# A change to a kernel

A Trainium2 kernel in raw Bass. Each change is traced through the code before it is run; then its result is given, and at the end why.

## The inputs

From the reference program:

~~~python
D_MODEL = 1024
BATCH = 1
SEQ = 256
DEPTH = 2
DEC_BATCH = 8
DEC_SEQ = 8
PAST_LEN = 1024
PAGE_SIZE = 128
N_MIXERS = 2
N_GDN_LAYERS = (DEPTH + 1) // 2
N_NSA_LAYERS = DEPTH // 2
RMS_EPS = 1e-6
GDN_QK_HEADS = 8
GDN_V_HEADS = 16
GDN_DK = 128
GDN_DV = 128
GDN_QK_DIM = GDN_QK_HEADS * GDN_DK
GDN_V_DIM = GDN_V_HEADS * GDN_DV
GDN_CONV_CH = 2 * GDN_QK_DIM + GDN_V_DIM
GDN_CONV_W = 4
GDN_CHUNK = 64
GDN_PROJ = GDN_CONV_CH + GDN_V_DIM + 2 * GDN_V_HEADS
NSA_HEADS = 16
NSA_KV_GROUPS = 4
NSA_GROUP_SIZE = NSA_HEADS // NSA_KV_GROUPS
NSA_DH = 64
NSA_Q_DIM = NSA_HEADS * NSA_DH
NSA_KV_DIM = NSA_KV_GROUPS * NSA_DH
NSA_N_KV = 6
NSA_N_GATES = 3
NSA_PROJ = NSA_Q_DIM + NSA_N_KV * NSA_KV_DIM + NSA_N_GATES * NSA_HEADS
CMP_STRIDE = 16
CMP_LEN = 2 * CMP_STRIDE
CMP_HIDDEN = 256
SEL_BLOCK = 64
SEL_TOPN = 8
WINDOW = 512
NSA_Q_BLOCK = 64
NEG_INF = -1e30
FORCE_SCORE = 1e9
D_FF = 2816
FFN_CONV_W = 3
kernel_name = "hybrid_gdn_nsa_convffn_step"
~~~

The reference program's inputs, by name, type and shape:

~~~text
x_prompt: float32 [1, 256, 1024]
x_sample: float32 [8, 8, 1024]
cache_nsa_kv: float32 [1, 80, 128, 4, 4, 64]
cache_nsa_win: float32 [1, 8, 512, 2, 4, 64]
state_gdn_s: float32 [1, 8, 16, 128, 128]
state_gdn_conv: float32 [1, 8, 3, 4096]
state_ffn_conv: float32 [2, 8, 2, 2816]
page_table: int32 [8, 8]
gdn_norm: float32 [1, 1024]
gdn_w_in: float32 [1, 1024, 6176]
gdn_conv_w: float32 [1, 4, 4096]
gdn_a_log: float32 [1, 16]
gdn_dt_bias: float32 [1, 16]
gdn_out_norm: float32 [1, 128]
gdn_w_out: float32 [1, 2048, 1024]
nsa_norm: float32 [1, 1024]
nsa_w_in: float32 [1, 1024, 2608]
nsa_cmp_pe: float32 [1, 2, 32, 64]
nsa_cmp_w1: float32 [1, 2, 32, 64, 256]
nsa_cmp_w2: float32 [1, 2, 256, 64]
nsa_w_out: float32 [1, 1024, 1024]
ffn_norm: float32 [2, 1024]
ffn_w_up: float32 [2, 1024, 5632]
ffn_conv_w: float32 [2, 3, 2816]
ffn_w_down: float32 [2, 2816, 1024]
final_norm: float32 [1024]
~~~

## The kernel

This version passes the check below. Parts that the changes do not touch are left out, as marked.

~~~python
from contextlib import ExitStack
import numpy as np
import concourse.bass as bass
from concourse import mybir
ALU = mybir.AluOpType
ACT = mybir.ActivationFunctionType
F32 = mybir.dt.float32
F32R = mybir.dt.float32r
I32 = mybir.dt.int32
AX = mybir.AxisListType
P = 128
D = 1024
KD = D // P
TP, NB, TQ = 256, 8, 8
# ... lines 15 to 17 left out
QKH, VH, DK = 8, 16, 128
# ... lines 19 to 27 left out
HEADS, GROUPS, DH = 16, 4, 64
REP = HEADS // GROUPS
Q_DIM = HEADS * DH
KV_DIM = GROUPS * DH
# ... lines 32 to 34 left out
WIN = 512
# ... lines 36 to 39 left out
PCMP = PSUB - 1
# ... lines 41 to 131 left out
class Steps:
    def __init__(self, sem, order, loop, lag):
        self.sem, self.order, self.at, self.first = sem, order, 0, len(order) if lag else 1 if loop else 0
        self.index = {name: n for n, name in enumerate(order)}
        assert len(self.index) == len(order)
    def step(self, name):
        assert self.order[self.at] == name, (name, self.order[self.at])
        self.at = (self.at + 1) % len(self.order)
        return 1
    def count(self, name, it=0):
        return it * len(self.order) + self.index[name] + 1 + self.first
    def all_before(self, it, extra=0):
# ... lines 144 to 162 left out
def build(nc, ins, outs, where, base_cols):
    ctx = ExitStack()
    with ctx:
        def sem(name):
            return ctx.enter_context(nc.semaphore(name))
        def steps(name, order, loop=False, lag=False):
            return Steps(sem(name), order, loop, lag)
# ... lines 170 to 174 left out
        psum = ctx.enter_context(nc.psum_tensor("psum", [P, 8, 512], F32))
# ... lines 176 to 293 left out
        def norm_stage(name, which, low=None, low_rounded=None, units=None):
# ... lines 295 to 298 left out
            def act(eng):
# ... lines 300 to 304 left out
                if low:
                    for k in range(KD):
                        eng.wait_ge(dve_steps.sem, dve_steps.count(f"scaled{k}"))
                        eng.copy(hT_rounded[:, k, :], low(k)).then_inc(x_hi, 1)
# ... lines 309 to 336 left out
        def stream(sp, name, source):
# ... lines 338 to 343 left out
            first = 1 if w0 == 0 else 0
# ... lines 345 to 356 left out
        def high_part(act, name, i, j, kn, free=False):
# ... lines 358 to 362 left out
            act.copy(dst[:, 0:kn * P], slot(w)[:, 0:kn * P]).then_inc(hi_done, 1)
# ... lines 364 to 384 left out
        def one(ap):
            return ap.rearrange("p o t -> p (o t)")
# ... lines 387 to 447 left out
        core = space.at
# ... lines 449 to 483 left out
        def act_gdn_in(act):
            act.sem_inc(rows_copied, 1)
# ... lines 486 to 488 left out
            def copy_rows(g):
                act.wait_ge(tails_turned, g + 1)
                act.copy(conv_rows[:, 1024 * g:1024 * g + 1024].rearrange("p (a b) -> p a b", a=2), psum[0:27, 4:6, :]).then_inc(rows_copied, 1)
            act.wait_ge(small_in, 16 * 4)
            act.copy(w_ab_hi, w_ab).then_inc(ab_split, 1)
# ... lines 494 to 547 left out
        ea = space.take(1, parts=VH)
# ... lines 549 to 556 left out
        def act_gates(act):
# ... lines 558 to 567 left out
            act.activation(ea, a_log, ACT.Exp).then_inc(act_steps.sem, act_steps.step("ea"))
# ... lines 569 to 577 left out
        def dve_gates(dve):
# ... lines 579 to 589 left out
            dve.wait_ge(act_steps.sem, act_steps.count("ea"))
            dve.tensor_tensor(gx[3], gx[3], gx[2], ALU.add).then_inc(dve_steps.sem, dve_steps.step("soft"))
            dve.wait_ge(dve_steps.sem, dve_steps.count("soft"))
            dve.tensor_scalar(gx[3], gx[3], ea, -1.0, ALU.mult, ALU.mult).then_inc(dve_steps.sem, dve_steps.step("g"))
# ... lines 594 to 661 left out
        both = lambda names: [f"{x}{h}" for x in names for h in range(2)]
# ... lines 663 to 699 left out
        def sp_compress(sp):
# ... lines 701 to 711 left out
            def store_pair(g, v):
                i = 2 * g + v
                for h in range(2):
                    sp.wait_ge(S5["dve"].sem, S5["dve"].count(f"snew{h}", i))
                    sp.dma_start(new[bass.ds(2 * i + h, 1)].rearrange("o k b v -> (o k) b v"), hd[h]["S0"]).then_inc(state_out, 16)
                    sp.dma_start(first[bass.ds(2 * i + h, 1)].rearrange("o k v -> (o k) v"), hd[h]["S"][:, 1, :]).then_inc(state_out, 16)
                sp.wait_ge(C["act"].sem, C["act"].count("s", i))
                if v == 0:
                    sp.dma_start(ck_dram[:, :, bass.ds(NC2 * g, NC2)], ck_stage).then_inc(cmp_out[0], 16)
                else:
                    sp.dma_start(cv_dram[:, bass.ds(2 * g, 2), :], cv_stage).then_inc(cmp_out[1], 16)
# ... lines 723 to 726 left out
            first = outs["gdn_s_prompt"].rearrange("l b h k v -> (l b h) k v")
# ... lines 728 to 805 left out
        def pe_core(pe):
            pe.sem_inc(S5["pe"].sem, S5["pe"].first)
            pe.sem_inc(C["pe"].sem, C["pe"].first)
# ... lines 809 to 813 left out
        def pe_core_pair(pe, i, v):
# ... lines 815 to 900 left out
            for h in range(2):
                d = hd[h]
                pe.wait_ge(dve_steps.sem, dve_steps.count(f"vn0{h}", i))
                pe.wait_ge(act_steps.sem, act_steps.count(f"qs{h}", i))
# ... lines 905 to 909 left out
                pe.matmul(psum[:, B_BANK[h], P:2 * P], kS[:, P:2 * P], d["S"][:, 0, :], start=True, stop=True).then_inc(pe_steps.sem, pe_steps.step(f"ks1{h}"))
# ... lines 911 to 939 left out
        def act_core(act):
            act.sem_inc(S5["act"].sem, 1)
            act.sem_inc(C["act"].sem, 1)
            act.sem_inc(state_out, 16)
            act.sem_inc(cmp_out[0], 16)
            act.sem_inc(cmp_out[1], 16)
            act.wait_ge(bias_pe, 1)
            act.copy(pe_bias, psum[:, 4, 0:4]).then_inc(bias_act, 1)
# ... lines 948 to 951 left out
        def act_core_pair(act, g, i, v):
# ... lines 953 to 955 left out
            act.copy(kS[:, 0:T], one(qkv[:, bass.ds(QKH + i, 1), :])).then_inc(act_steps.sem, act_steps.step("k"))
            act.copy(qS, one(qkv[:, bass.ds(i, 1), :])).then_inc(act_steps.sem, act_steps.step("q"))
            act.wait_ge(S5["pool"].sem, S5["pool"].count("spread1", i - 1))
            act.wait_ge(pe_steps.sem, pe_steps.all_before(i))
            for h in range(2):
                act.copy(hd[h]["v"][:, 0:T], one(qkv[:, bass.ds(2 * QKH + 2 * i + h, 1), :])).then_inc(act_steps.sem, act_steps.step(f"v{h}"))
            act.wait_ge(pe_steps.sem, pe_steps.count("ktok", i))
            act.copy(ktok, psum[:, B_BANK[1], 0:W3].rearrange("p (u c) -> p u c", u=3)).then_inc(act_steps.sem, act_steps.step("ktok"))
# ... lines 964 to 979 left out
            for h in range(2):
                act.wait_ge(pe_steps.sem, pe_steps.count(f"vtok{h}", i))
                for u in range(3):
                    r = P if u < 2 else TS
                    last = act.activation(hd[h]["R"][0:r, u, :], psum[0:r, A_BANK[h], u * P:(u + 1) * P], ACT.Copy,
                                          scale=gtok[0:r, u, C_B, bass.ds(2 * i + h, 1)])
                last.then_inc(act_steps.sem, act_steps.step(f"r{h}"))
            for h in range(2):
                act.wait_ge(pe_steps.sem, pe_steps.count(f"ks{h}", i))
                act.activation(hd[h]["vn"][TS:P, 2, :], psum[TS:P, B_BANK[h], 3 * P:4 * P], ACT.Copy,
                               scale=gtok[TS:P, 2, C_N, bass.ds(2 * i + h, 1)]).then_inc(act_steps.sem, act_steps.step(f"qs{h}"))
            copy_turned_rows(act, i, 6)
            copy_turned_rows(act, i, 7)
            for h in range(2):
                act.wait_ge(pe_steps.sem, pe_steps.count(f"o{h}", i))
                act.copy(one(o_heads[:, bass.ds(2 * i + h, 1), :]), psum[:, A_BANK[h], 0:T]).then_inc(act_steps.sem, act_steps.step(f"o{h}"))
# ... lines 996 to 998 left out
        def dve_core(dve):
            dve_steps, pe_steps, act_steps, pool_steps = S5["dve"], S5["pe"], S5["act"], S5["pool"]
            dve.sem_inc(dve_steps.sem, dve_steps.first)
# ... lines 1002 to 1008 left out
            col = lambda parts, u, c, i, h: gtok[0:parts, u, c, bass.ds(2 * i + h, 1)]
            with dve.Fori(0, QKH) as i:
                for h in range(2):
                    dve.wait_ge(pe_steps.sem, pe_steps.all_before(i))
                    dve.tensor_scalar(row_src[h], rows4[:, 0:2, :], ident[0:VH, bass.ds(2 * i + h, 1)], None, ALU.mult).then_inc(dve_steps.sem, dve_steps.step(f"row{h}"))
# ... lines 1014 to 1080 left out
                    dve.tensor_copy(hd[h]["S"][:, 0, :], psum[:, B_BANK[h], 0:P]).then_inc(dve_steps.sem, dve_steps.step(f"s1{h}"))
# ... lines 1082 to 1092 left out
                    dve.scalar_tensor_tensor(out=hd[h]["S"][:, 1, :], in0=hd[h]["S"][:, 0, :], scalar=hd[h]["egc"][:, TP - 1:TP],
                                                    in1=psum[:, B_BANK[h], 3 * P:4 * P], op0=ALU.mult, op1=ALU.add).then_inc(dve_steps.sem, dve_steps.step(f"s2{h}"))
# ... lines 1095 to 1099 left out
        def pool_core(pool):
            pool.sem_inc(S5["pool"].sem, S5["pool"].first)
# ... lines 1102 to 1107 left out
        def pool_core_pair(pool, g, i, v):
# ... lines 1109 to 1111 left out
            for h in range(2):
                pool.dma_start(hd[h]["S0"], st[bass.ds(2 * i + h, 1)].rearrange("o k b v -> (o k) b v")).then_inc(state_in, 16)
# ... lines 1114 to 1130 left out
        S6 = dict(pe=steps("gate_norm_pe", [f"sum{g}" for g in range(8)] + [f"wide{j}" for j in range(VH)]),
                  act=steps("gate_norm_act", [f"sq{g}" for g in range(8)] + ["root"]),
                  dve=steps("gate_norm_dve", [f"gated{g}" for g in range(4)] + ["inv"] + [f"out{j}" for j in range(VH)]))
        o_hi = rounded("gated_high", o_heads)
        o_lo = rounded("gated_low", z)
        def act_gate_norm(act):
# ... lines 1137 to 1142 left out
            for u in range(2):
                high_part(act, "gdn_out", 0, u, VH, free=True)
            for j in range(VH):
                act.wait_ge(S6["dve"].sem, S6["dve"].count(f"out{j}"))
                act.copy(o_hi[:, j, :], z[:, j, :]).then_inc(x_hi, 1)
# ... lines 1148 to 1185 left out
        def pe_add(pe, name, high, low, kn, from_tile=None):
            w0, n = UNITS[name]
            pe.wait_ge(x_lo, split_count(name) if from_tile is None else SPLITS[name][0] + from_tile)
# ... lines 1189 to 1194 left out
        def ffn_stage(l):
# ... lines 1196 to 1211 left out
            tap_done = steps(f"ffn{l}_first_tap", [f"tap{u}" for u in range(NFT)])
            silu_done = steps(f"ffn{l}_silu", [f"silu{u}" for u in range(NFT)])
            conv_done = steps(f"ffn{l}_conv", [x for u in range(NFT) for x in conv_steps(f"{u}", FP)])
            def tile(sl, k, lane):
                return sl[:, 0:KD * 256].rearrange("p (k g n) -> p k g n", k=KD, g=2)[:, k, lane, :]
            def source(n, sl):
                v = ins["ffn_w_up"][l].rearrange("(k p) (g n) -> p k g n", p=P, g=2)
                dst = sl[:, 0:KD * 256].rearrange("p (k g n) -> p k g n", k=KD, g=2)
                return [(dst[:, :, g, :], v[:, :, g, bass.ds(n * P, P)]) for g in range(2)]
# ... lines 1221 to 1245 left out
            def act(eng):
                eng.sem_inc(rows_copied, 1)
# ... lines 1248 to 1252 left out
                def hidden_high(u):
                    eng.wait_ge(lane_free[1], multiplied(u))
                    eng.copy(hidden_hi[:, u, :], hid[:, u, :]).then_inc(x_hi, 1)
                def copy_rows(g, n):
                    eng.wait_ge(tails_turned, g + 1)
                    eng.copy(rows[:, 512 * g:512 * g + n * P], psum[0:nt, 4, 0:n * P]).then_inc(rows_copied, 1)
                for u in range(NFT):
# ... lines 1260 to 1268 left out
                    if u + 2 < NFT:
                        high_part(eng, up, 0, u + 2, KD * 2, free=True)
                    elif u + 2 == NFT:
                        high_part(eng, down, 0, 0, NFT, free=True)
# ... lines 1273 to 1281 left out
                high_part(eng, down, 0, 1, NFT, free=True)
# ... lines 1283 to 1327 left out
        def nsa_stages():
# ... lines 1329 to 1339 left out
            cv = space.take(NB, KV_DIM, parts=NCMP)
            ckT_p = space.take(2, PCMP)
            cv_p = space.take(KV_DIM, parts=PCMP)
# ... lines 1343 to 1349 left out
            qT = space.take(8, T)
            kvT = space.take(12, T)
            rows_s = space.take(NKV * KV_DIM, parts=TS)
            after_rows_s = space.at
            rows_p = space.take(2, NKV * KV_DIM)
# ... lines 1355 to 1362 left out
            K_SEL, V_SEL, K_WIN, V_WIN = (slice(x * KV_DIM, (x + 1) * KV_DIM) for x in (2, 3, 4, 5))
# ... lines 1364 to 1387 left out
            def act_in(act):
                act.wait_ge(wg_in, 16)
                act.copy(w_gate_hi, w_gate).then_inc(gate_split, 1)
                for n in range(10):
                    for l in range(2):
                        act.wait_ge(tile_done[l], product_count("nsa_in", n // 4, n % 4, l))
                        if l == 0 and n + 2 < 10:
                            high_part(act, "nsa_in", 0, n + 2, KD * 2, free=True)
                        src = bank("nsa_in", n % 4, l)[:, 0:T]
                        if n < 4:
                            ins_ = act.activation(qT[:, 2 * n + l, :], src, ACT.Copy, scale=float(DH) ** -0.5)
                        else:
                            ins_ = act.copy(kvT[:, 2 * (n - 4) + l, :], src)
# ... lines 1401 to 1404 left out
            def pool_in(pool):
                pool.dma_start(w_gate, ins["nsa_w_in"][0].rearrange("(k p) n -> p k n", p=P)[:, :, Q_DIM + NKV * KV_DIM:]).then_inc(wg_in, 16)
# ... lines 1407 to 1411 left out
                pool.tensor_tensor(w_gate_lo, w_gate, w_gate_hi, ALU.subtract).then_inc(gate_split, 1)
                pool.wait_ge(att_in, 64)
            space.at = work
            w1_again = [space.take(16, CHID, off=ring_at + 2 * SLOT), space.take(16, CHID)]
            sub = space.take(2, 8, 4 * PSUB)
            after_sub = space.at
# ... lines 1418 to 1435 stand in the diff
                     dve=steps("rows_dve", ["g0", "g2", "g4", "g6", "g8", "den", "gate", "gtok", "gwide", "gpick", "gsum"]
                               + [f"sub{n}" for n in range(8)] + ["k", "v"]),
                     act=steps("rows_act", ["g1", "g3", "g5", "g7", "gexp"] + [f"sub{n}" for n in range(8)] + ["hk", "hv"]))
            same_q = table("same_q")
            def rows_dst(tb, rows, q):
                return (rows_p[:, tb, 512 * q:512 * (q + 1)] if tb < 2 else rows_s[:, 512 * q:512 * (q + 1)])
# ... lines 1442 to 1482 left out
            def sub_copies(eng, kind):
                n = 0
                for kv in range(2):
                    for g in range(4):
                        for s2 in range(2):
                            if s2 == (kind == "act"):
                                src = kvT[64 * (g % 2):64 * (g % 2) + DH, 2 * kv + g // 2, 0:TP].rearrange("p (n m s) -> p m n s", m=8, s=2)[:, :, :, s2]
                                dst = sub[64 * s2:64 * s2 + DH, kv, :, g * PSUB:(g + 1) * PSUB]
                                (eng.tensor_copy if kind == "dve" else eng.copy)(dst, src).then_inc(R[kind].sem, R[kind].step(f"sub{n}"))
                                n += 1
            def act_rows(act):
                act_steps, pe_steps = R["act"], R["pe"]
                for n, (tb, rows, q) in enumerate(groups):
                    if n % 2:
                        act.wait_ge(pe_steps.sem, pe_steps.count(f"g{n}"))
                        act.copy(rows_dst(tb, rows, q), psum[0:rows, n % 4, :]).then_inc(act_steps.sem, act_steps.step(f"g{n}"))
# ... lines 1499 to 1507 left out
            def dve_rows(dve):
# ... lines 1509 to 1536 left out
                dve.tensor_copy(cv_p, psum[0:PCMP, 1, 0:KV_DIM]).then_inc(dve_steps.sem, dve_steps.step("v"))
            def pool_rows(pool):
# ... lines 1539 to 1544 left out
                pool.dma_start(kvp, rows_p[:, :, 0:4 * KV_DIM]).then_inc(stored, 16)
                pool.dma_start(wp, rows_p[:, :, 4 * KV_DIM:]).then_inc(stored, 16)
                pool.dma_start(outs["kv_rows_sample"].rearrange("l b q c g d -> (l b q) (c g d)"), rows_s[:, 0:4 * KV_DIM]).then_inc(stored, 16)
                for b in range(NB):
                    pool.dma_start(outs["win_sample"][0, b].rearrange("w c g d -> w (c g d)")[WIN - TQ:, :],
                                   rows_s[b * TQ:(b + 1) * TQ, 4 * KV_DIM:]).then_inc(stored, 16)
                n_stored[0] += 11
                load_keys(pool, 0)
# ... lines 1553 to 1555 left out
            qs, s0, s1, p1 = space.take(TP), space.take(2, 2, P), space.take(2, 2, TP), space.take(2, 4 * P)
            assert space.at <= cut
            space.at = idle_at + KD * T
            p0, sc_p, mx_p, sm_p, c_p = space.take(2, 2 * P), space.take(2, 2 * PCMP), space.take(2, 6), space.take(2, 6), space.take(2, 6)
            assert space.at <= ring_at
            gate_pairs = one(w_gate)[:, 0:96].rearrange("p (h x) -> p h x", h=2)
            mixed_parts = one(w_gate)[:, 96:96 + 3 * DH]
            ck_now = one(gate_pick)[:, 0:2 * NCMP].rearrange("p (a b) -> p a b", a=2)
            cv_now = one(gate_wide)[0:NCMP, 0:KV_DIM]
# ... lines 1565 to 1570 left out
            pc = space.take(2, 2 * P, off=xpg_at + 2 * WIN + 64, parts=PCMP)
            assert xpg_at + 2 * WIN + 64 + 4 * P <= xpg_at + 2 * (GP + TP + NB * (GP + TQ)) * 2 + 8 * 27
            space.at = work
            v_sel = space.take(NPG, KV_DIM)
            v_win = space.take(WIN // P, KV_DIM)
# ... lines 1576 to 1585 left out
            cmpe = space.take(FREE_BLKS, FREE_BLKS)
            pTn = space.take(2 * P, parts=TS)
            o_wide = space.take(P)
            o_s = o_wide[:, 0:DH]
            assert space.at <= size
            A = dict(pe=steps("ahead_pe", ["t0", "t1", "cmp", "t2", "pc", "ir", "t3", "is", "t4", "t5"]),
# ... lines 1592 to 1598 stand in the diff
            AO = dict(pe=steps("prompt_out_pe", [f"g{n}" for n in range(4)]),
                      dve=steps("prompt_out_dve", ["g0", "g2"]), act=steps("prompt_out_act", ["g1", "g3"]))
            X_BANK, T_BANK_K, Y_BANK, Z_BANK, P_BANK = (0, 1, 2), 3, 4, 5, (6, 7)
            FIRST_BANKS = (3, 0, 1, 2, 6, 7)
            v_in, k_out, v_out, zeroed = sem("sample_v_in"), sem("key_window_stored"), sem("value_window_stored"), sem("q2_zeroed")
            win_out = outs["win_sample"].rearrange("l b w c j d -> (l b) w (c j d)")
            LAST = NB - 1
            def stream_mixed(sp):
# ... lines 1607 to 1612 left out
                def store_window(it, c0, src, done):
                    dst = win_out[bass.ds(it, 1)].rearrange("o w c -> (o w) c")[:, c0:c0 + KV_DIM]
                    sp.dma_start(dst[0:P - TQ, :], src[TQ:P, 0, :]).then_inc(done, 16)
                    sp.dma_start(dst[P - TQ:WIN - TQ, :].rearrange("(t p) c -> p t c", p=P), src[:, 1:, :]).then_inc(done, 16)
                for n in range(2):
                    load_out(n)
                sp.sem_inc(k_out, 16)
# ... lines 1620 to 1625 stand in the diff
                            sp.wait_ge(M["pe"].sem, M["pe"].count("o", it - 1))
                        if g == 1:
# ... lines 1628 to 1636 stand in the diff
                for n in range(2, 4):
# ... lines 1638 to 1653 stand in the diff
                for j in range(4):
                    src = k_sel[:, 4 * (n % 2) + j, :] if n < 4 else k_win[:, j, :]
                    gp = n // 2 if n < 4 else n - 4
                    last = pe.transpose(psum[:, b, j * P:(j + 1) * P], src[:, gp * P:(gp + 1) * P], ident)
                last.then_inc(A["pe"].sem, A["pe"].step(f"t{n}"))
            def act_turn_keys(act, n, it, first=False):
                act.wait_ge(A["pe"].sem, A["pe"].count(f"t{n}", it))
                dst = kT[:, n // 2, 512 * (n % 2):512 * (n % 2 + 1)] if n < 4 else kTw[:, n - 4, :]
                act.copy(dst, psum[:, FIRST_BANKS[n] if first else T_BANK_K, :]).then_inc(A["act"].sem, A["act"].step(f"t{n}"))
            def pe_compressed_scores(pe, it):
# ... lines 1664 to 1666 left out
                last.then_inc(A["pe"].sem, A["pe"].step("cmp"))
            def pe_turn_compressed(pe, it):
                pe.wait_ge(A["dve"].sem, A["dve"].count("pcmp", it))
                pe.transpose(psum[:, Z_BANK, 0:P], sc_wide, ident).then_inc(A["pe"].sem, A["pe"].step("pc"))
            def pe_importance(pe, it):
                pe.wait_ge(A["dve"].sem, A["dve"].count("pc", it))
                pe.matmul(psum[:, Z_BANK, P:P + FREE_BLKS], pcT, table("overlap")[0:NCMP, :], start=True, stop=True).then_inc(A["pe"].sem, A["pe"].step("ir"))
            def pe_importance_sum(pe, it):
                pe.wait_ge(A["dve"].sem, A["dve"].count("ir", it))
                pe.matmul(psum[:, Z_BANK, 2 * P:2 * P + FREE_BLKS], table("group_sum"), imp_r, start=True, stop=True).then_inc(A["pe"].sem, A["pe"].step("is"))
            def pe_mixed(pe):
                pe.sem_inc(M["pe"].sem, M["pe"].first)
                pe.wait_ge(zeroed, 2)
                pe_turn_keys(pe, 0, 0, first=True)
                pe.wait_ge(A["act"].sem, A["act"].count("q", 0))
                pe_turn_keys(pe, 1, 0, first=True)
                pe_compressed_scores(pe, 0)
                pe_turn_keys(pe, 2, 0, first=True)
                pe_turn_compressed(pe, 0)
                pe_importance(pe, 0)
                pe_turn_keys(pe, 3, 0, first=True)
# ... lines 1688 to 1693 stand in the diff
                    pe_mixed_part(pe, i, 1)
                pe_mixed_part(pe, LAST, 1, last=True)
            def pe_mixed_part(pe, i, gp, last=False):
                ps, ds, as_ = M["pe"], M["dve"], M["act"]
                it = i + 1
                rows_of = [slice(64 * h, 64 * h + DH) for h in range(2)]
# ... lines 1700 to 1702 left out
                    for g in range(GROUPS):
                        done = pe.matmul(psum[group_rows[g], bank_, c0:c0 + n], q2[rows_of[g % 2], g // 2, :], keys(rows_of[g % 2], g // 2), start=True, stop=True)
                    return done
                def sequence_outputs(c0, pieces):
                    for n, (p_of, v_of) in enumerate(pieces):
                        for g in range(GROUPS):
# ... lines 1709 to 1715 stand in the diff
                        pe.matmul(psum[:, P_BANK[h], c0:c0 + P], qs[rows_of[h], 0:P], kvT[rows_of[h], keys + gp, 0:P], start=True, stop=True)
                for t in range(2):
                    for h in range(2):
                        if t == 1 and h == 1:
                            pe.wait_ge(A["act"].sem, A["act"].count("t5", i))
                            pe.wait_ge(A["dve"].sem, A["dve"].count("scmp", i))
                        done = pe.matmul(psum[:, P_BANK[h], 256 + 16 * t:256 + 16 * t + PCMP], qs[rows_of[h], t * P:(t + 1) * P], ckT_p[rows_of[h], gp, :], start=True, stop=True)
                done.then_inc(ps.sem, ps.step("sa"))
                sequence_scores(Y_BANK, 128, TS, lambda lo, x: kvT[lo, 8 + x, TP:T])
                sequence_scores(Y_BANK, 64, TS, lambda lo, x: kvT[lo, 4 + x, TP:T])
                sequence_scores(X_BANK[2], 0, WIN, lambda lo, x: kTw[lo, x, :]).then_inc(ps.sem, ps.step("win"))
                sequence_scores(X_BANK[0], 0, 512, lambda lo, x: kT[lo, x, 0:512])
                sequence_scores(X_BANK[1], 0, 512, lambda lo, x: kT[lo, x, 512:1024]).then_inc(ps.sem, ps.step("sel"))
                if not last:
                    pe_turn_keys(pe, 0, it)
                    pe.wait_ge(ds.sem, ds.count("ssn", i))
                    pe.wait_ge(A["act"].sem, A["act"].count("q", it))
                    pe_turn_keys(pe, 1, it)
                    pe_compressed_scores(pe, it)
                pe.wait_ge(as_.sem, as_.count("ewin", i))
                for j in range(4):
                    done = pe.transpose(psum[:, X_BANK[2], j * P:(j + 1) * P], sw[:, j * P:(j + 1) * P], ident)
                done.then_inc(ps.sem, ps.step("ptw"))
                pe.wait_ge(as_.sem, as_.count("ea", i))
# ... lines 1740 to 1745 left out
                done.then_inc(ps.sem, ps.step("ta"))
                pe.wait_ge(as_.sem, as_.count("esel", i))
# ... lines 1748 to 1750 left out
                done.then_inc(ps.sem, ps.step("pts"))
                pe.transpose(psum[0:TS, Z_BANK, 0:P], ss[:, PAST:], ident)
                pe.transpose(psum[0:TS, Z_BANK, P:2 * P], sw[:, WIN:], ident).then_inc(ps.sem, ps.step("ptn"))
                pe.wait_ge(as_.sem, as_.count("pc", i))
                for h in range(2):
                    o = psum[:, P_BANK[h], 0:4 * DH].rearrange("p (b d) -> p b d", b=4)
                    for t in range(2):
                        pe.matmul(o[:, 3 * t, :], pc[:, h, t * P:(t + 1) * P], cv_p[:, (2 * gp + h) * DH:(2 * gp + h + 1) * DH], start=True, stop=True)
                    for x, vc in ((0, V_SEL), (1, V_WIN)):
                        done = pe.matmul(o[:, 1 + x, :], p0[:, h, x * P:(x + 1) * P], rows_p[:, 0, head_cols(vc, h)], start=True, stop=True)
                done.then_inc(ps.sem, ps.step("oa"))
# ... lines 1762 to 1764 left out
                pe.wait_ge(as_.sem, as_.count("ptw", i))
                pe.wait_ge(A["act"].sem, A["act"].count("cv", i))
                pe.wait_ge(v_in, 144 * (i + 1))
                for c0, keys in ((0, 4), (TP, 8)):
                    for h in range(2):
                        done = pe.matmul(psum[:, P_BANK[h], c0:c0 + TP], qs[rows_of[h], P:TP], kvT[rows_of[h], keys + gp, 0:TP], start=True, stop=True)
                done.then_inc(ps.sem, ps.step("sb"))
                if not last:
                    pe_turn_compressed(pe, it)
                sequence_outputs(0, [(lambda r: pcT[:, r], lambda c: cv_now[:, c])]).then_inc(ps.sem, ps.step("ocmp"))
# ... lines 1775 to 1777 left out
                pe.wait_ge(as_.sem, as_.count("pts", i))
                sequence_outputs(DH, [old(0, v_sel, j) for j in range(8)] + [new(0, V_SEL)]).then_inc(ps.sem, ps.step("o"))
                if not last:
                    pe_importance(pe, it)
                pe.wait_ge(as_.sem, as_.count("eb", i))
# ... lines 1783 to 1786 left out
                done.then_inc(ps.sem, ps.step("tb"))
                if not last:
                    pe_turn_keys(pe, 3, it)
                pe.wait_ge(as_.sem, as_.count("p1", i))
                for h in range(2):
                    for x, vc in ((0, V_SEL), (1, V_WIN)):
                        for y in range(2):
                            done = pe.matmul(psum[:, P_BANK[h], x * DH:(x + 1) * DH], p1[:, h, (2 * x + y) * P:(2 * x + y + 1) * P], rows_p[:, y, head_cols(vc, h)],
                                             start=(y == 0), stop=(y == 1))
                done.then_inc(ps.sem, ps.step("ob"))
                if not last:
# ... lines 1798 to 1800 left out
                    pe.wait_ge(A["dve"].sem, A["dve"].count("is", it))
                pe.wait_ge(ds.sem, ds.count("red", i))
                pe.transpose(psum[:, Z_BANK, 0:P], o_wide, ident).then_inc(ps.sem, ps.step("ot"))
            def act_take_q(act, it):
                act.copy(ck_now, ckT[:, :, bass.ds(NCMP * it, NCMP)])
                done = act.copy(q2.rearrange("p a (r q) -> p (a r) q", r=4), qT[:, :, bass.ds(TP + TQ * it, TQ)])
                done.then_inc(A["act"].sem, A["act"].step("q"))
            def act_take_values(act, it):
                act.copy(cv_now, one(cv[:, bass.ds(it, 1), :])).then_inc(A["act"].sem, A["act"].step("cv"))
            def act_compressed(act, it):
# ... lines 1811 to 1818 stand in the diff
                act_compressed(act, 0)
                for n in range(2, 6):
                    act_turn_keys(act, n, 0, first=True)
                act_take_values(act, 0)
                with act.Fori(0, 4) as i:
                    act_mixed_part(act, i)
# ... lines 1825 to 1837 stand in the diff
                        exponent(s0[:, h, x, :], h, 1 + x)
                        done = exponent(sc_p[:, h, x * PCMP:(x + 1) * PCMP], h, 3 * x)
                done.then_inc(as_.sem, as_.step("ea"))
                act.wait_ge(ds.sem, ds.count("mwin", i))
                act.activation(sw, sw, ACT.Exp, bias=mx[:, 2:3], accum_out=sm[:, 2:3]).then_inc(as_.sem, as_.step("ewin"))
                if not last:
                    act.wait_ge(ps.sem, ps.count("sel", i))
# ... lines 1845 to 1847 left out
                act.wait_ge(ps.sem, ps.count("ptw", i))
                act.copy(pT[:, 8:12, :], psum[:, X_BANK[2], :].rearrange("p (a b) -> p a b", a=4)).then_inc(as_.sem, as_.step("ptw"))
                act.wait_ge(ds.sem, ds.count("msel", i))
                act.activation(ss, ss, ACT.Exp, bias=mx[:, 1:2], accum_out=sm[:, 1:2]).then_inc(as_.sem, as_.step("esel"))
                act.wait_ge(ps.sem, ps.count("ta", i))
                act.copy(p0, psum[:, P_BANK[0]:P_BANK[1] + 1, 0:2 * P]).then_inc(as_.sem, as_.step("p0"))
                act.copy(pc, psum[0:PCMP, P_BANK[0]:P_BANK[1] + 1, 2 * P:4 * P]).then_inc(as_.sem, as_.step("pc"))
                if not last:
                    act_compressed(act, it)
                act.wait_ge(ps.sem, ps.count("pts", i))
                act.copy(pT[:, 0:8, :].rearrange("p (y a) b -> p y (a b)", y=2), psum[:, X_BANK[0]:X_BANK[1] + 1, :]).then_inc(as_.sem, as_.step("pts"))
# ... lines 1859 to 1861 left out
                for h in range(2):
                    for x in range(2):
                        done = exponent(s1[:, h, x, :], h, 4 + x)
                done.then_inc(as_.sem, as_.step("eb"))
                if not last:
                    act_turn_keys(act, 3, it)
# ... lines 1868 to 1873 stand in the diff
                    act_take_values(act, it)
            n14 = FREE_BLKS
            def dve_compressed_max(dve, it):
                a = A["dve"]
                dve.wait_ge(A["pe"].sem, A["pe"].count("cmp", it))
                dve.tensor_tensor(sc, psum[:, Y_BANK, 0:NCMP], table("bias_cmp"), ALU.add).then_inc(a.sem, a.step("scmp"))
                dve.wait_ge(a.sem, a.count("scmp", it))
                dve.tensor_reduce(mx[:, 0:1], sc, AX.X, ALU.max, negate=True).then_inc(a.sem, a.step("mcmp"))
            def dve_compressed_scale(dve, it):
                a = A["dve"]
                dve.wait_ge(A["act"].sem, A["act"].count("ecmp", it))
# ... lines 1885 to 1887 left out
            def dve_take(dve, name, dst, src, it):
                dve.wait_ge(A["pe"].sem, A["pe"].count(name, it))
                dve.tensor_copy(dst, src).then_inc(A["dve"].sem, A["dve"].step(name))
            def dve_rank(dve, it):
                a = A["dve"]
                dve.wait_ge(a.sem, a.count("is", it))
# ... lines 1894 to 1898 left out
                dve.tensor_tensor(cmpe, cmpe, table("earlier", n14), ALU.mult).then_inc(a.sem, a.step("eqe"))
# ... lines 1900 to 1905 left out
            def dve_mixed(dve):
                dve.sem_inc(M["dve"].sem, M["dve"].first)
# ... lines 1908 to 1912 left out
                dve_take(dve, "pc", pcT, psum[0:NCMP, Z_BANK, 0:P], 0)
                dve_take(dve, "ir", imp_r, psum[:, Z_BANK, P:P + n14], 0)
                dve_take(dve, "is", imp, psum[:, Z_BANK, 2 * P:2 * P + n14], 0)
# ... lines 1916 to 1921 left out
            def dve_mixed_part(dve, i, gp, last=False):
                ps, ds, as_ = M["pe"], M["dve"], M["act"]
                it = i + 1
                slopes = [table("slopes")[:, bass.ds(i + 4 * gp + 4 * h, 1)] for h in range(2)]
                banks = psum[:, P_BANK[0]:P_BANK[1] + 1, :]
                gates = gate_pairs[:, :, bass.ds(6 * i, 6)]
                dve.wait_ge(ps.sem, ps.count("sa", i))
# ... lines 1929 to 1938 left out
                new = one(table("bias_new", NB)[:, bass.ds(i, 1), :])
                dve.wait_ge(ps.sem, ps.count("win", i))
# ... lines 1941 to 1944 left out
                dve.wait_ge(ps.sem, ps.count("sel", i))
# ... lines 1946 to 1948 left out
                dve.wait_ge(A["dve"].sem, A["dve"].count("pen", i))
# ... lines 1950 to 1953 left out
                dve.wait_ge(as_.sem, as_.count("ea", i))
# ... lines 1955 to 1962 left out
                dve.wait_ge(ps.sem, ps.count("ptn", i))
                dve.tensor_copy(pTn, psum[0:TS, Z_BANK, 0:2 * P]).then_inc(ds.sem, ds.step("ptn"))
                dve.wait_ge(ps.sem, ps.count("oa", i))
# ... lines 1966 to 1969 left out
                dve.tensor_reduce(o_tok[:, 0, :, bass.ds(DH * i, DH)], o_parts[:, :, 0:3, :].rearrange("p h b d -> p h d b"), AX.X, ALU.add).then_inc(ds.sem, ds.step("reda"))
                dve.wait_ge(ps.sem, ps.count("sb", i))
# ... lines 1972 to 1976 left out
                dve.wait_ge(as_.sem, as_.count("esel", i))
                dve.reciprocal(sm[:, 1:3], sm[:, 1:3]).then_inc(ds.sem, ds.step("inv"))
                dve.wait_ge(ds.sem, ds.count("inv", i))
                gate = one(gate_s[:, bass.ds(i, 1), :])
                dve.tensor_copy(cc[:, 0:1], gate[:, 0:1])
                dve.tensor_tensor(cc[:, 1:3], sm[:, 1:3], gate[:, 1:3], ALU.mult).then_inc(ds.sem, ds.step("c"))
                if not last:
                    dve.wait_ge(ps.sem, ps.count("ocmp", i))
                    dve_take(dve, "pc", pcT, psum[0:NCMP, Z_BANK, 0:P], it)
                dve.wait_ge(as_.sem, as_.count("eb", i))
# ... lines 1987 to 1991 left out
                dve.wait_ge(ps.sem, ps.count("o", i))
# ... lines 1993 to 1997 left out
                if not last:
                    dve_take(dve, "is", imp, psum[:, Z_BANK, 2 * P:2 * P + n14], it)
                dve.wait_ge(ps.sem, ps.count("ob", i))
# ... lines 2001 to 2004 left out
                dve.tensor_reduce(o_tok[:, 1, :, bass.ds(DH * i, DH)], o_parts[:, :, 3:6, :].rearrange("p h b d -> p h d b"), AX.X, ALU.add).then_inc(ds.sem, ds.step("redb"))
                if not last:
                    dve_rank(dve, it)
                dve.wait_ge(ps.sem, ps.count("ot", i))
                ot = psum[0:DH, Z_BANK, 0:P].rearrange("p (t e q) -> p t e q", t=8, e=2)
                for e in range(2):
                    dve.tensor_copy(hT[64 * e:64 * e + DH, :, bass.ds(TP + TQ * i, TQ)], ot[:, :, e, :]).then_inc(ds.sem, ds.step(f"oT{e}"))
            out_blocks = [(tb, half) for tb in range(2) for half in range(2)]
            def pe_prompt_out(pe):
                pe.wait_ge(M["dve"].sem, M["dve"].count("redb", LAST))
# ... lines 2015 to 2020 left out
            def prompt_out(eng, kind):
                for n, (tb, half) in enumerate(out_blocks):
                    if n % 2 == (kind == "act"):
                        eng.wait_ge(AO["pe"].sem, AO["pe"].count(f"g{n}"))
                        (eng.tensor_copy if kind == "dve" else eng.copy)(
                            hT[:, 4 * half:4 * half + 4, tb * P:(tb + 1) * P], psum[:, n, :].rearrange("p (a b) -> p a b", a=4)).then_inc(AO[kind].sem, AO[kind].step(f"g{n}"))
            def act_out(act):
                act.copy(out_hi, hT).then_inc(x_hi, 1)
# ... lines 2029 to 2053 left out
        def final_stage():
# ... lines 2055 to 2057 left out
            s = dict(pe=steps("y_turned", [f"g{n}" for n in range(6)]),
                     dve=steps("y_copied_dve", ["g0", "g2", "g4"]), act=steps("y_copied_act", ["g1", "g3", "g5"]))
# ... lines 2060 to 2064 left out
            def copy(eng, kind):
                for n, (tb, rows, half) in enumerate(blocks):
                    if n % 2 == (kind == "act"):
                        eng.wait_ge(s["pe"].sem, s["pe"].count(f"g{n}"))
                        dst = y[0:rows, tb, 512 * half:512 * half + 512]
                        (eng.tensor_copy if kind == "dve" else eng.copy)(dst, psum[0:rows, n, :]).then_inc(s[kind].sem, s[kind].step(f"g{n}"))
# ... lines 2071 to 2081 left out
            return dict(pe=pe, copy=copy, pool=pool)
# ... lines 2083 to 2169 left out
        def _(act):
# ... lines 2171 to 2212 left out
            fin["copy"](act, "act")
        @block.vector
        def _(dve):
# ... lines 2216 to 2258 left out
            fin["copy"](dve, "dve")
# ... lines 2260 to 2304 left out
def kernel(**inputs):
# ... lines 2306 to 2317 left out
    outs = {name: nc.dram_tensor(f"out_{name}_dram", shape, _mybir.dt.float32, kind="ExternalOutput").ap()
# ... lines 2319 to 2322 left out
~~~

## The check

Each version is built for the chip and then run in the instruction-level simulator with its race detector on. The run must end, and the outputs must be finite and agree with the reference within bounds. A version can fail by a data race, a semaphore race, a deadlock, NaN or inf, wrong values, a read of memory that it has not written, or a refusal by the build. The simulator fills memory that was never written with NaN and refuses most reads of bytes that still belong to an earlier tile.

## Change 1, to the kernel above

~~~diff
--- before.py
+++ after.py
@@ -1418,18 +1418,20 @@
             k_sel = space.take(NPG, KV_DIM)
             k_win = space.take(WIN // P, KV_DIM)
             after_k = space.at
-            k_in = sem("sample_k_in")
+            k_in, kw_in = sem("sample_k_in"), sem("sample_k_window_in")
             kv_rows = ins["cache_nsa_kv"].rearrange("l g s c j d -> (l g) s (c j d)")
             win_rows = ins["cache_nsa_win"].rearrange("l b (t p) c j d -> (l b) p t (c j d)", p=P)
-            def load_keys(pool, it, before=None):
+            def load_keys(pool, it, pages_free=None, window_free=None):
                 pages = [pool.value_load(pages_sb[0:1, bass.ds(NPG * it + g, 1)], min_val=0, max_val=NPOOL - 1) for g in range(NPG)]
-                if before is not None:
-                    before()
+                if pages_free is not None:
+                    pages_free()
                 for g in range(NPG):
                     src = kv_rows[bass.ds(pages[g], 1)].rearrange("o s c -> (o s) c")
                     pool.dma_start(k_sel[:, g, :], src[:, K_SEL]).then_inc(k_in, 16)
                 w = win_rows[bass.ds(it, 1)].rearrange("o p t c -> (o p) t c")
-                pool.dma_start(k_win, w[:, :, 0:KV_DIM]).then_inc(k_in, 16)
+                if window_free is not None:
+                    window_free()
+                pool.dma_start(k_win, w[:, :, 0:KV_DIM]).then_inc(kw_in, 16)
             hid_p = space.take(2, 2 * 4 * PCMP, off=xpg_at)
             groups = [(tb, rows, q) for tb, rows in ((0, P), (1, P), (2, TS)) for q in range(3)]
             R = dict(pe=steps("rows_pe", [f"g{n}" for n in range(9)] + ["gt", "gw", "hk", "hv", "ok", "ov"]),
@@ -1592,7 +1594,7 @@
                      act=steps("ahead_act", ["q", "t0", "t1", "ecmp", "t2", "t3", "t4", "t5", "cv"]),
                      dve=steps("ahead_dve", ["scmp", "mcmp", "icmp", "pcmp", "pc", "ir", "is", "gt", "eq", "eqe", "gte", "rank", "pen"]))
             M = dict(pe=steps("mixed_pe", ["sa", "win", "sel", "ptw", "ta", "pts", "ptn", "oa", "sb", "ocmp", "o", "tb", "ob", "ot"], lag=True),
-                     act=steps("mixed_act", ["q", "ea", "ewin", "ptw", "esel", "p0", "pc", "pts", "eb", "p1"], lag=True),
+                     act=steps("mixed_act", ["ea", "ewin", "ptw", "esel", "p0", "pc", "pts", "eb", "p1", "q"], lag=True),
                      dve=steps("mixed_dve", ["s00", "s01", "sc0", "sc1", "m0", "mc", "swin", "swn", "mwin", "ssel", "ssn", "spen", "msel", "pv",
                                              "inva", "ca", "ptn", "mula", "reda", "s10", "s11", "m1", "inv", "c", "invb", "cb", "mul", "red",
                                              "mulb", "redb", "oT0", "oT1"], lag=True))
@@ -1620,6 +1622,8 @@
                 sp.sem_inc(v_out, 16)
                 sp.wait_ge(stage_closed, 4 * 8)
                 with sp.Fori(0, NB) as it:
+                    sp.wait_ge(kw_in, 16 * (it + 1))
+                    store_window(it, 0, k_win, k_out)
                     for g in range(NPG):
                         page = sp.value_load(pages_sb[0:1, bass.ds(NPG * it + NB * NPG + g, 1)], min_val=0, max_val=NPOOL - 1)
                         if g == 0:
@@ -1628,9 +1632,7 @@
                             sp.wait_ge(v_out, 32 * it + 16)
                         src = kv_rows[bass.ds(page, 1)].rearrange("o s c -> (o s) c")
                         sp.dma_start(v_sel[:, g, :], src[:, V_SEL]).then_inc(v_in, 16)
-                    sp.wait_ge(k_in, 144 * (it + 1))
                     sp.dma_start(v_win, win_rows[bass.ds(it, 1)].rearrange("o p t c -> (o p) t c")[:, :, KV_DIM:]).then_inc(v_in, 16)
-                    store_window(it, 0, k_win, k_out)
                     sp.wait_ge(v_in, 144 * (it + 1))
                     store_window(it, KV_DIM, v_win, v_out)
                 sp.wait_ge(AO["pe"].sem, AO["pe"].count("g3"))
@@ -1638,16 +1640,20 @@
                     load_out(n)
             def pool_mixed(pool):
                 with pool.Fori(1, NB) as it:
-                    def free():
+                    def pages_free():
+                        pool.wait_ge(A["pe"].sem, A["pe"].count("t3", it - 1))
+                    def window_free():
                         pool.wait_ge(A["pe"].sem, A["pe"].count("t5", it - 1))
                         pool.wait_ge(k_out, 32 * it + 16)
-                    load_keys(pool, it, free)
+                    load_keys(pool, it, pages_free, window_free)
                 pool.wait_ge(k_out, 32 * NB + 16)
                 pool.wait_ge(v_out, 32 * NB + 16)
                 pool.wait_ge(stored, 16 * n_stored[0])
             def pe_turn_keys(pe, n, it, first=False):
                 if n == 0:
-                    pe.wait_ge(k_in, 144 * (it + 1))
+                    pe.wait_ge(k_in, 128 * (it + 1))
+                if n == 4:
+                    pe.wait_ge(kw_in, 16 * (it + 1))
                 if not first:
                     pe.wait_ge(A["act"].sem, A["act"].count(f"t{n - 1}", it) if n else A["act"].count("t5", it - 1))
                 b = FIRST_BANKS[n] if first else T_BANK_K
@@ -1688,6 +1694,7 @@
                 pe_importance_sum(pe, 0)
                 pe_turn_keys(pe, 4, 0, first=True)
                 pe_turn_keys(pe, 5, 0, first=True)
+                pe.wait_ge(A["act"].sem, A["act"].count("t5", 0))
                 with pe.Fori(0, 4) as i:
                     pe_mixed_part(pe, i, 0)
                 with pe.Fori(4, LAST) as i:
@@ -1709,7 +1716,7 @@
                             done = pe.matmul(psum[group_rows[g], X_BANK[2], c0:c0 + DH], p_of(group_rows[g]), v_of(slice(g * DH, (g + 1) * DH)),
                                              start=(n == 0), stop=(n == len(pieces) - 1))
                     return done
-                pe.wait_ge(as_.sem, as_.count("q", i))
+                pe.wait_ge(as_.sem, as_.count("q", i - 1))
                 pe.wait_ge(ds.sem, ds.count("mulb", i - 1))
                 for c0, keys in ((0, 4), (P, 8)):
                     for h in range(2):
@@ -1811,8 +1818,9 @@
                 act.wait_ge(A["dve"].sem, A["dve"].count("mcmp", it))
                 act.activation(sc, sc, ACT.Exp, bias=mx[:, 0:1], accum_out=sm[:, 0:1]).then_inc(A["act"].sem, A["act"].step("ecmp"))
             def act_mixed(act):
-                act.sem_inc(M["act"].sem, M["act"].first)
+                act.sem_inc(M["act"].sem, M["act"].first - 1)
                 act.wait_ge(zeroed, 2)
+                act_take_pair(act, 0).then_inc(M["act"].sem, 1)
                 act_take_q(act, 0)
                 act_turn_keys(act, 0, 0, first=True)
                 act_turn_keys(act, 1, 0, first=True)
@@ -1825,13 +1833,13 @@
                 with act.Fori(4, LAST) as i:
                     act_mixed_part(act, i)
                 act_mixed_part(act, LAST, last=True)
+            def act_take_pair(act, it):
+                return act.copy(qs, one(qT[:, bass.ds(it, 1), 0:TP]))
             def act_mixed_part(act, i, last=False):
                 ps, ds, as_ = M["pe"], M["dve"], M["act"]
                 it = i + 1
                 def exponent(s, h, x):
                     return act.activation(s, s, ACT.Exp, bias=mx_p[:, h, x:x + 1], accum_out=sm_p[:, h, x:x + 1])
-                act.wait_ge(ps.sem, ps.count("sb", i - 1))
-                act.copy(qs, one(qT[:, bass.ds(i, 1), 0:TP])).then_inc(as_.sem, as_.step("q"))
                 act.wait_ge(ds.sem, ds.count("mc", i))
                 for h in range(2):
                     for x in range(2):
@@ -1868,6 +1876,7 @@
                 act.wait_ge(ps.sem, ps.count("tb", i))
                 act.copy(p1, psum[:, P_BANK[0]:P_BANK[1] + 1, :]).then_inc(as_.sem, as_.step("p1"))
                 if not last:
+                    act_take_pair(act, it).then_inc(as_.sem, as_.step("q"))
                     act_turn_keys(act, 4, it)
                     act_turn_keys(act, 5, it)
                     act.wait_ge(ps.sem, ps.count("ocmp", i))
~~~

### Trace

1. The diff in order.
 - `load_keys`: the pages keep `k_in` (8 DMAs, 128 per trip). The window DMA into `k_win` goes to a new semaphore `kw_in` (16 per trip). The single `before` becomes `pages_free` and `window_free`.
 - `M["act"]`: "q" moves from first to last of ten steps.
 - `stream_mixed`: the wait and the `k_win` store move to the top of the trip.
 - `pool_mixed`: pages wait for "t3"; the window waits for "t5" and `k_out`.
 - `pe_turn_keys`: `k_in` 128*(it+1) at n = 0, `kw_in` 16*(it+1) at n = 4.
 - `pe_mixed`: a new wait for act "t5", 0.
 - `pe_mixed_part`: waits for "q", i-1 instead of "q", i.
 - `act_mixed`: seed first-1, then a copy into `qs`. `act_mixed_part` loses the "sb" wait and the `qs` copy, and gains `act_take_pair` after "p1".

2. `k_in` counts. Trip 0 issues 8 page DMAs of 16 each, making 128; PE waits for 128. Trip 3 ends at 512 and the wait is 128*4 = 512. Trip 7 ends at 1024, the wait is 1024. Could a later trip's pages fill an earlier count? Pages of trip it are issued after `A["pe"].count("t3", it - 1)`, and t3 of it-1 comes after PE has passed the `k_in` wait of it-1. Only one trip is in flight, so the shared-semaphore hazard that the Trainium skill's DMA page describes does not arise.

3. `k_sel` reuse. The source is `k_sel[:, 4 * (n % 2) + j, :] if n < 4`, so t0 to t3 are all its printed PE readers; t4 and t5 read `k_win`. The skill's TensorE page states that matmuls complete in program order, so t3's increment covers t0 to t2. An overwrite after t3 is ordered.

4. `kw_in` and `k_win`. Trip 0: 16, awaited by SP and PE as 16. Trip it: the pool waits for t5 of it-1 (last PE read) and `k_out` 32*it+16. SP seeds `k_out` with 16 and adds 32 per trip: before trip 1 it reaches 48, and 32+16 = 48. Before trip 7 it reaches 240, and 224+16 = 240. The end wait, 32*8+16 = 272, is met. Both readers hold the overwrite back, and the SP wait on `kw_in` precedes its own store, so no later increment can meet it early.

5. Does SP's earlier wait make a cycle? SP trip it needs kw_in(it), which needs t5(it-1) and the k store of SP trip it-1. t5(it-1) is issued in PE part it-2, which needs values of sequence it-2 (`v_in, 144 * (i + 1)`), loaded by SP trip it-2. That trip is earlier than SP trip it. PE part i needs t4(i+1), hence kw_in(i+1), hence t5(i) from part i-1 and the k store of SP trip i. That store stands at the top of trip i, after trip i-1, whose page loads wait for "o", i-2. Every edge goes backwards.

6. Does the pool stall itself? In trip it it issues pages after t3(it-1), then blocks for t5(it-1). t4(it-1) needs kw_in of it-1, already issued one pool trip earlier. No cycle.

7. `M["act"]` arithmetic. `lag=True` gives first = 10. The seed is 9, and the `qs` copy adds 1, giving 10. PE at i = 0 waits for count("q", -1) = -10+9+1+10 = 10, so it needs the copy. At i = 3 it waits for 20+10+10 = 40; three parts of ten plus 10 is 40. At i = 7 it is 80, reached after parts 0 to 6. The last part makes nine steps without "q", and no printed waiter asks for it. Code order ea, ewin, ptw, esel, p0, pc, pts, eb, p1, q matches the list, so the `step` assertion holds.

8. Overwriting `qs`. Its readers are the "sa" and "sb" matmuls of part i. `act_take_pair(act, it)` follows `act.wait_ge(ps.sem, ps.count("tb", i))` and the p1 copy. "tb" stands after "sb" in PE order, so both reads are complete. The removed "sb" wait is covered by a stronger one.

9. What did the old "q" wait imply that is now missing? At part i it implied that ACT had finished all of part i-1, with t4, t5 and cv of sequence i. The new one implies everything through p1. The first matmuls of part i write banks 6 and 7; their readers are p1 (before q), and the vector engine's "mulb", awaited in the next line. X banks 0 and 1 were read by "pts", before q. X bank 2 was read on DVE before "mulb".

10. Part 0: t4 and t5 of the first sequence use `FIRST_BANKS` 6 and 7, which ACT copies after the early `qs` copy. Would "sa" of part 0 overwrite them, or collide in the bank? The added `pe.wait_ge(A["act"].sem, A["act"].count("t5", 0))` stands before the loop. It also covers t1 to t3 in banks 0 to 2, ACT being FIFO.

11. `kTw` and `kT` of sequence i: the "win" and "sel" scores stand after the wait for act "t5", i inside the t == 1, h == 1 branch, before "sa" is signalled. `cv_now` has its own wait, `count("cv", i)`, before "ocmp". DVE proceeds on "sa", which still implies act t5 of i; only the cv copy is later, and DVE does not touch that in the printed lines. Y bank has the "scmp" wait.

12. First `qs` copy: the source `qT` columns 0:256 come from ACT's own `act_in`. `act_take_q(act, 0)`, the following instruction, already read the same blocks under the same `zeroed` wait, so the source is ready. The destination: `qs` is placed in omitted lines, so what its bytes held before is not printed. Formerly the copy came after t0 to t5; now only `zeroed` and the rows stage precede it. The neighbouring `q2` is written under the same wait. No printed line shows a reader still active on the `qs` bytes.

13. Legality: the `qs` copy is SBUF to SBUF on ACT with a dynamic index up to 7 of 8 blocks, in bounds. One semaphore is added; the total is not formable. The moved store uses the same rows and shapes.

14. Weighing. The riskiest new access is the "sa" write to banks 6 and 7 ahead of ACT's remaining work; the t5 wait before the loop and p1 preceding q close it. The early `qs` write rests partly on omitted placement. The forecast is that the version passes.

Verdict before the run: it passes the check (chance of passing: 77 in 100).

### Result

The version passed the check. It also gave the right result on a Trainium2 chip.

## Why change 1 passed

A near version failed with a data race:

~~~text
PsumBankConflict: PSUM bank conflict (core 0): Activation READ(psum) and the earlier PE WRITE(psum) both use PSUM bank 6, partitions 0-31, and nothing orders them: the earlier instruction is PE instruction #5910 and engine Activation is only synchronized with PE instructions through #5899.
Prior Instruction I-6787 :  PE Matmult out=[dt.float32@psum_set+3344:[[4096, 128], [1, 15]]] in=[dt.float32@sbuf_stages_set+8069:[[30232, 64], [1, 15]], dt.float32@sbuf_resident_set+20151:[[22840, 64], [1, 128]]] start_tensor_calc=True stop_tensor_calc=True tile_size=(64, 128) tile_position=(0, 0) 
[cut]
~~~

From that version to this one:

~~~diff
--- before.py
+++ after.py
@@ -1695,4 +1695,5 @@
                 pe_turn_keys(pe, 4, 0, first=True)
                 pe_turn_keys(pe, 5, 0, first=True)
+                pe.wait_ge(A["act"].sem, A["act"].count("t5", 0))
                 with pe.Fori(0, 4) as i:
                     pe_mixed_part(pe, i, 0)
~~~

The weakest place is part 0. PE's first `pe_turn_keys` calls use `FIRST_BANKS = (3, 0, 1, 2, 6, 7)`, so t4 and t5 lie in banks 6 and 7, which are also `P_BANK`, the banks of the "sa" matmuls. Before the change, the wait for "q" at i = 0 could be met only after ACT had copied t5, since "q" stood in `act_mixed_part`. Now `act_take_pair(act, 0)` precedes those copies, and `count("q", i - 1)` at i = 0 is 10, reached by the seed of 9 plus that copy. It no longer implies t4 or t5.

The added `pe.wait_ge(A["act"].sem, A["act"].count("t5", 0))` restores the order.

The near version lacks only that line. Its PE write at psum+3344 is 6*512 + 272, and 272 is `256 + 16 * t` with t = 1: 15 columns of the h = 0 compressed prompt scores. The existing t5 wait stands only at t = 1, h = 1, one matmul later. The ACT read is likely the t4 copy, the one that reads bank 6: after #5899 come four t5 transposes, four "sa" products and three compressed ones, ending at #5910.

The deciding rule, that two engines may not use one bank and quadrant unordered, is in the message and the Trainium skill's PSUM page.

The trace in hindsight. Step 10 decided it: it asked whether "sa" of part 0 would meet t4 and t5 in banks 6 and 7, and closed that with the added t5 wait, which is the very line the near version lacks. Step 9 prepared it by listing what the old "q" wait implied.

The counts in steps 2, 4 and 7 recompute: 128, 512 and 1024; 48, 240 and 272; 10, 40 and 80.

Step 12 left the earlier contents of the `qs` bytes open because the placement is omitted; the pass shows no conflict there in the simulator. Step 9 rests on left-out vector lines for X bank 2, and step 5 on left-out lines for where PE issues t4 and t5 inside a part.

To carry over. When a semaphore step is moved earlier in a software-pipelined loop, list everything the old wait implied for the first trip, including prologue tiles put in banks that the loop body reuses, and find the wait that now covers each.
